# A change to a kernel

A Trainium2 kernel in raw Bass. Each change is traced through the code before it is run; then its result is given, and at the end why.

## The inputs

From the reference program:

~~~python
D_MODEL = 1024
BATCH = 1
SEQ = 256
DEPTH = 1
N_META = 16
RET_HEADS = 8
RET_QK_DIM = 128
RET_V_DIM = 128
RET_CHUNK = 128
ROPE_BASE = 10000.0
LRU_WIDTH = D_MODEL
LRU_BLOCKS = 4
LRU_BLOCK = LRU_WIDTH // LRU_BLOCKS
CONV_WIDTH = 4
LRU_C = 8.0
FFN_HIDDEN = ((8 * D_MODEL // 3 + 255) // 256) * 256
RET_QK = RET_HEADS * RET_QK_DIM
RET_V = RET_HEADS * RET_V_DIM
IN_COLS = 2 * RET_QK + 2 * RET_V + 2 * LRU_WIDTH + 2 * D_MODEL
NORM_EPS = 1e-6
CHUNK = 64
D_MIX = D_MODEL
D_MLSTM = D_MIX // 2
N_MLSTM_HEADS = 4
DH_MLSTM = D_MLSTM // N_MLSTM_HEADS
CONV_W = 4
D_GMLP = D_MIX - D_MLSTM
N_GMLP_GROUPS = 8
DG_GMLP = D_GMLP // N_GMLP_GROUPS
GMLP_BLOCK = 128
D_IN = 4 * D_MLSTM + 2 * N_MLSTM_HEADS + 2 * D_GMLP
N_EXPERT_GROUPS = 4
EXPERTS_PER_GROUP = 8
N_EXPERTS = N_EXPERT_GROUPS * EXPERTS_PER_GROUP
TOP_K = 2
D_FF_EXPERT = 512
MOE_BLOCK = 128
EPS = 1e-6
_drawn_inputs = setup_inputs
def setup_inputs(seed=0):
    out = dict(first_inputs(seed))
    for name, value in second_inputs(seed + 1).items():
        if name != "x":
            out[name + "_2"] = value
    return out
def setup_inputs(seed=0):
    import zlib
    import numpy as np
    out = dict(_drawn_inputs(seed))
    spreads = {}
    factors = {'lru_ba': 64.0,
     'lru_bx': 44.841,
     'b_igate_2': 64.0,
     'g_mlstm_out_2': 12.014,
     'g_gmlp_v_2': 49.28,
     'b_spatial_2': 64.0,
     'g_gmlp_out_2': 11.611,
     'b_router_group_2': 48.812,
     'b_router_expert_2': 24.703,
     'final_g_2': 8.382,
     'ffn_norm_w': 2.741,
     'norm2_g_2': 7.123}
    for name, (base, spread) in spreads.items():
        noise = np.random.default_rng([zlib.crc32(name.encode()), seed]).standard_normal(out[name].shape)
        drawn = base * np.exp(spread * noise) if base else spread * noise
        out[name] = __import__('jax').numpy.asarray(drawn.astype(out[name].dtype))
    for name, factor in factors.items():
        out[name] = (out[name] * factor).astype(out[name].dtype)
    return out
~~~

## The kernel

This version passes the check below. Parts that the changes do not touch are left out, as marked.

~~~python
from contextlib import ExitStack
import numpy as np
import concourse.bass as bass
from concourse import mybir
F32 = mybir.dt.float32
F32R = mybir.dt.float32r
ALU = mybir.AluOpType
ACT = mybir.ActivationFunctionType
AX = mybir.AxisListType
P = 128
D = 1024
KT = D // P
T = 256
NM = 16
TT = T + NM
# ... lines 16 to 31 left out
def tables():
    f = np.float32
    inv = (f(10000.0) ** (-np.arange(0, 128, 2, dtype=f) / f(128))).astype(f)
    ang = (np.arange(TT, dtype=f)[:, None] * inv[None, :]).astype(f)
    cos, sin = np.cos(ang).astype(f), np.sin(ang).astype(f)
    rot = np.zeros((P, 2, TT), f)
# ... lines 38 to 40 left out
    d = np.arange(TT)[None, :] - np.arange(P)[:, None]
# ... lines 42 to 65 left out
    return {
        "rot": rot.reshape(P, 2 * TT), "dec": dec.astype(f).reshape(P, H1 * TT),
# ... lines 68 to 121 left out
def build(nc, io, out):
    with ExitStack() as ctx:
# ... lines 124 to 128 left out
        R = sb("R", [P, NREG, RSZ])
        xm = R[0:NM, 3, 0:1024]
        RB = sb("RB", [P, TT])
# ... lines 132 to 140 left out
        with ExitStack() as cut:
# ... lines 142 to 144 left out
            ah, al = sbr("ah", [P, KT, TT]), sbr("al", [P, KT, TT])
# ... lines 146 to 160 left out
        def flat(v):
            return v.rearrange("p a b -> p (a b)")
# ... lines 163 to 168 left out
        square = flat(st[:, 2:4, :])
        lruT = R[:, 4, 0:8 * 275].rearrange("p (a b) -> p a b", a=8)
        rotC, rotS = st[:, 0, 0:TT], st[:, 1, 0:TT]
        vm = st[0:NM, 2:4, :].rearrange("p a b -> p (a b)")
        cT, rT, iT = reg(3, 8 * TT, 8), reg(8, 8 * TT, 8), reg(9, 8 * TT, 8)
        aT, tT = reg(4, 8 * TT, 8), reg(2, 8 * TT, 8)
        dec = reg(7)[:, 0:H1 * TT].rearrange("p (a b) -> p a b", a=H1)
        kT, qT, V = reg(1, 8 * TT, 8), reg(6, 2048, 8), reg(5, 2048, 2)
# ... lines 177 to 179 left out
        zf = iT[:, :, NM:TT]
# ... lines 181 to 197 left out
        XH = flat(al)[:, 0:2048].rearrange("p (a k q) -> p a k q", a=2, k=KT)
        XL = flat(bh).rearrange("p (a k q) -> p a k q", a=2, k=KT)
# ... lines 200 to 240 left out
        s_sa, s_sc, s_sqr = sem("scan_act"), sem("scan_dve"), sem("scan_sqrt")
# ... lines 242 to 433 left out
        def gpsimd(e):
# ... lines 435 to 445 left out
            for dst, src in (
                    (st[:, 0:2, 0:TT], io["rot"].rearrange("p (a b) -> p a b", a=2)),
# ... lines 448 to 457 left out
            e.dma_start(reg(7)[:, 0:H1 * TT], io["dec"]).then_inc(s_dec, 16)
# ... lines 459 to 493 left out
        def tensor(e):
# ... lines 495 to 519 left out
            def columns(name, q, x):
# ... lines 521 to 523 left out
                o = psum[b][:, at:at + TT - a]
# ... lines 525 to 527 left out
                for k in range(KT):
                    e.matmul(o, l[:, k, :], x[0][:, k, a:TT], start=k == 0, stop=False)
                    e.matmul(o, h[:, k, :], x[1][:, k, a:TT], start=False, stop=False)
                    t = e.matmul(o, h[:, k, :], x[0][:, k, a:TT], start=False, stop=k == KT - 1)
# ... lines 532 to 561 left out
            def lru_gates(k):
# ... lines 563 to 568 left out
                for x in range(2):
                    if k:
                        e.wait_ge(s_gate, 2 * (k - 1) + x + 1)
                    for c in range(2):
                        t = e.matmul(psum[6 + x][:, 0:TT], w_lru[:, x, g, c, j * P:(j + 1) * P], cT[:, 2 * g + c, :],
                                     start=c == 0, stop=c == 1)
                    t.then_inc(s_gm, 1)
            def scores(h):
# ... lines 577 to 583 left out
                e.matmul(psum[5][:, 0:128], kT[:, h, NM + P:TT], qT[:, h, P:2 * P], start=True, stop=True).then_inc(s_hs, 1)
# ... lines 585 to 667 left out
            def m_turn(half):
                e.wait_ge(s_m, 2 * half + 2)
                e.wait_ge(s_gl, 4)
                for g in range(2):
                    turn4((2, 5, 6, 7)[2 * half + g], GB, 4 * half + 2 * g).then_inc(s_mt, 1)
# ... lines 673 to 785 left out
            def ws_turn(half):
                e.wait_ge(s_spa, 16)
                if half == 0:
                    e.wait_ge(s_qc, 4)
                b = 6 + half
                for g in range(4):
                    t = turn(psum[b][:, g * P:(g + 1) * P], wsp[:, 4 * half + g, :], P)
# ... lines 793 to 816 left out
            def spatial(half):
                e.wait_ge(s_vn, 3)
                e.wait_ge(s_ws, 2)
                b = 6 + half
                for g in range(4 * half, 4 * half + 4):
# ... lines 822 to 824 left out
            def y_turn(half):
                if half:
# ... lines 827 to 831 left out
                for g in range(2):
                    turn4((2, 5)[g] if half else (6, 7)[g], Y, 4 * half + 2 * g).then_inc(s_yt, 1)
# ... lines 834 to 894 left out
            def experts(NQ):
                SEL, SELT, WCOL, XG, YH, YL, SW, HP, HT = expert_tiles()
# ... lines 897 to 1052 left out
            e.wait_ge(s_cf, 2)
            over = e.value_load(flag[0:1, 0:1], min_val=0, max_val=1)
            with e.If(over == 1):
                experts(PAIRS[0])
            with e.Else():
                experts(PAIRS[1])
        def expert_tiles():
            SW, WCOL = R[:, 3, 1536:2048].rearrange("p (i n) -> p i n", i=2), sml[:, 16:18]
            XG = [R[:, a, 0:2048].rearrange("p (k n) -> p k n", k=8) for a in (2, 5)]
            YH, YL = flat(bl)[:, 0:1024], flat(bl)[:, 1024:2048]
            HT = R[:, 3, 0:512].rearrange("p (k n) -> p k n", k=4)
            return sel2[:, :, :, :], selt[:, :, :], WCOL, XG, YH, YL, SW, tmpb[:, 0, :], HT
        def scalar(e):
            Copy = ACT.Copy
            def total(src, dst, m=P, w=D):
                return e.activation(square[0:m, 0:w], src, ACT.Square, accum_out=dst)
            state = [0]
            def hi():
                c = state[0]
                if c == len(pieces):
                    return
                state[0] += 1
                i, k, kn, n = pieces[c]
                if i == 0:
                    e.wait_ge(s_first[c], 16)
                elif c == PIECES[i][0]:
                    e.wait_ge(*ring_turn(i))
                if c >= NW:
                    e.wait_ge(s_mm, USED[c - NW])
                e.activation(cut_view(wh, c), ring_piece(c), Copy).then_inc(s_hi, 1)
            def two(g, dst, b, sem_in, sem_out):
                e.wait_ge(sem_in, g % 4 + 1)
                e.activation(dst, psum[b][:, :].rearrange("p (a b) -> p a b", a=2), Copy).then_inc(sem_out, 1)
            def norm_hi(k):
                e.wait_ge(s_nt, k + 1)
                e.activation(ah[:, k, :], psum[3 + k % 5][:, 0:TT], Copy, scale=pc("mix_norm_w", k)).then_inc(s_nh, 1)
            def x_hi(r, j0, b, dst, scale):
                e.wait_ge(s_nt, 8 * r + j0 + 2)
                for k in (j0, j0 + 1):
                    e.activation(dst[:, k, :], psum[b][:, (k - j0) * T:(k - j0 + 1) * T], Copy,
                                 scale=pc(scale, k)).then_inc(s_nh, 1)
            e.dma_start(prow[0][0:8, :], par_rows(first_cut[0])).then_inc(s_mix, 16)
            e.dma_start(desc, io["desc"]).then_inc(s_desc, 16)
            for name, page, at, n in cuts[0::2]:
                e.dma_start(prow[page][at:at + n, :], par_rows(name)).then_inc(s_par, 16)
            e.wait_ge(s_parT, 1)
            for k in range(4):
                norm_hi(k)
            for k in (4, 6):
                hi()
                norm_hi(k)
                norm_hi(k + 1)
            hi()
            for i in range(3):
                m = SPAN[i][1]
                if i:
                    e.wait_ge(s_sq, i)
                else:
                    e.wait_ge(s_xc[0], 48)
                    e.wait_ge(s_xc[1], 32)
                total(xm if i == 0 else X[:, i - 1, :], sml[0:m, i:i + 1], m).then_inc(s_sq, 1)
            def softplus(x):
                if x == 0:
                    e.wait_ge(s_spl, 1)
                    e.activation(tmp8, tmp8, ACT.Exp, scale=-1.0).then_inc(s_spa_, 1)
                else:
                    e.wait_ge(s_spl, 3)
                    e.activation(tmp8, tmp8, ACT.Ln).then_inc(s_spa_, 1)
            def lru_gates(k):
                for x, (o, bn) in enumerate(((rT, "lru_ba"), (iT, "lru_bx"))):
                    e.wait_ge(s_gm, 2 * k + x + 1)
                    e.activation(o[:, k, :], psum[6 + x][:, 0:TT], ACT.Sigmoid, bias=pc(bn, k)).then_inc(s_gate, 1)
            def v_out(c):
                for x, i in enumerate((1, 2, 0)):
                    m = SPAN[i][1]
                    e.wait_ge(s_mm, ACC[f"v{c}", i])
                    e.wait_ge(s_np, 3)
                    o = vm[:, c * 512:(c + 1) * 512] if i == 0 else V[:, i - 1, c * 512:(c + 1) * 512]
                    e.activation(o, psum[(3, 0)[c] + x][0:m, :], Copy, scale=sml[0:m, i:i + 1]).then_inc(s_ea, 1)
            def head_out(h):
# ... lines 1133 to 1139 stand in the diff
                    e.activation(st[:, i, 256:384], psum[b][:, i * P:(i + 1) * P], ACT.Square,
                                 accum_out=ssq[:, i, h:h + 1]).then_inc(s_hc, 1)
                e.activation(O[:, :, h * P:(h + 1) * P], psum[b][:, 0:2 * P].rearrange("p (a b) -> p a b", a=2),
                             Copy).then_inc(s_hc, 1)
            def gate_out(name, dst, c, func, scaled=False):
                b = PROJ[NAMES.index(name)][2]
                for i in (1, 2):
                    e.wait_ge(s_mm, ACC[name, i])
                    e.activation(dst[:, i - 1, c * 512:(c + 1) * 512], psum[b[i - 1]][:, :], func,
                                 scale=sml[:, i:i + 1] if scaled else 1.0).then_inc(s_ea, 1)
            def decays(half):
                e.wait_ge(s_gate, 8 * half + 8)
                e.wait_ge(s_conv, 32)
                e.wait_ge(s_spl, 6)
# ... lines 1154 to 1163 stand in the diff
            for q in range(4):
                if q >= 2:
                    softplus(q - 2)
                hi()
            for q in range(4):
                hi()
                lru_gates(2 * q)
                lru_gates(2 * q + 1)
                if q == 2:
                    decays(0)
            v_out(0)
            for q in range(4):
                hi()
                if q == 0:
                    decays(1)
                if q == 1:
                    roots(0)
                if q == 3:
                    roots(1)
            v_out(1)
            for q in range(16):
                hi()
# ... lines 1186 to 1192 stand in the diff
                if q >= 2:
                    head_out(q - 1)
            gate_out("gr1", GR, 1, ACT.Silu, True)
            for q in range(4):
                hi()
                if q in (1, 2):
                    head_out(q + 2)
            gate_out("gb0", GB, 0, ACT.Sigmoid, True)
            for q in range(4):
                hi()
                if q in (1, 2):
                    head_out(q + 4)
            gate_out("gb1", GB, 1, ACT.Sigmoid, True)
            def z_hi(k):
                e.wait_ge(s_zm, k + 1)
                e.activation(bh[:, k, :], zf[:, k, :], Copy).then_inc(s_zh, 1)
            def z_gelu(k):
                e.wait_ge(*OUT[f"lg{k // 4}", k % 4])
                e.activation(LG[:, k, :], LG[:, k, :], ACT.Gelu_apprx_tanh).then_inc(s_zg, 1)
            for k in range(KT):
                hi()
                if k == 0:
                    head_out(7)
                z_gelu(k)
                if k:
                    z_hi(k - 1)
            for q in range(4):
                hi()
                if q == 0:
                    z_hi(7)
            for q in range(4):
                hi()
            for q in range(4):
                if q == 1:
                    for g in range(4):
                        two(g, bh[:, 2 * g:2 * g + 2, :], (2, 5, 6, 7)[g], s_gt, s_gh)
                hi()
            e.wait_ge(s_ho, 8)
            gate_out("ga0", GA, 0, ACT.Sigmoid, True)
            for q in range(4):
                hi()
            gate_out("ga1", GA, 1, ACT.Sigmoid, True)
            for q in range(4):
                hi()
            for q in range(4):
                hi()
                if q == 2:
                    for g in range(2):
                        two(g, ah[:, 2 * g:2 * g + 2, 0:T], (2, 5, 6, 7)[g], s_mt, s_mh)
            for q in range(4):
                hi()
                if q == 0:
                    for g in range(2, 4):
                        two(g, ah[:, 2 * g:2 * g + 2, 0:T], (2, 5, 6, 7)[g], s_mt, s_mh)
            for q in range(4):
                hi()
                if q == 2:
                    x_hi(1, 0, 2, bh, "ffn_norm_w")
                    x_hi(1, 2, 5, bh, "ffn_norm_w")
            for i in (1, 2):
                e.wait_ge(*OUT["wo1", i])
                e.wait_ge(s_sq, 2 + i)
                total(X[:, i - 1, :], sml[:, i:i + 1]).then_inc(s_sq, 1)
            def hidden_hi(j):
                nk = (512 if j < 5 else 256) // P
                for i in (1, 2):
                    e.wait_ge(s_ft, 2 * j + i)
                    e.activation(ah[:, 4 * (j % 2):4 * (j % 2) + nk, (i - 1) * P:i * P],
                                 psum[1 + i][:, 0:nk * P].rearrange("p (a c) -> p a c", a=nk), Copy).then_inc(s_fh, 1)
            for j in range(7):
                n = 512 if j < 5 else 256
                if j < 6:
                    for q, _ in enumerate(pieces_of(f"g{j}")):
                        if j and q == 1:
                            hidden_hi(j - 1)
                        hi()
                        if j == 0 and q == 0:
                            x_hi(1, 4, 6, bh, "ffn_norm_w")
                            x_hi(1, 6, 7, bh, "ffn_norm_w")
                    if j == 0:
                        e.wait_ge(s_np, 4)
                    for i in (1, 2):
# ... lines 1275 to 1277 left out
                        e.activation(gates2(i)[:, 0:n], psum[i - 1][:, 0:n], ACT.Silu, scale=sml[:, i:i + 1]).then_inc(s_ea, 1)
# ... lines 1279 to 1296 left out
            for c in range(2):
# ... lines 1298 to 1307 left out
                e.activation(QK[:, 0, c * 512:(c + 1) * 512], psum[3 * c][:, :], Copy, scale=sml[:, 1:2]).then_inc(s_ea, 1)
            e.wait_ge(s_gif, 1)
            for i in range(2):
                t = e.activation(sml[:, 112 + 8 * i:120 + 8 * i], psum[2][:, 8 * i:8 * i + 8], Copy, scale=sml[:, 1 + i:2 + i])
# ... lines 1312 to 1316 left out
            e.activation(rows(2), rows(2), ACT.Exp, scale=-1.0).then_inc(s_ra, 1)
# ... lines 1318 to 1323 left out
            e.activation(rows(0), rows(0), ACT.Exp, scale=-1.0).then_inc(s_ra, 1)
# ... lines 1325 to 1330 left out
            e.activation(flat(cqT), flat(cqT), ACT.Silu).then_inc(s_cs, 1)
# ... lines 1332 to 1342 left out
            for i in (1, 2):
                e.wait_ge(s_mm, ACC["vm", i])
                e.activation(VE[:, i - 1, :, 0:128], psum[i - 1][:, :].rearrange("p (h d) -> p h d", h=4),
                             Copy, scale=sml[:, i:i + 1]).then_inc(s_ea, 1)
# ... lines 1347 to 1350 left out
            def y_hi(g, j0, b):
                e.wait_ge(s_yt, g + 1)
                for j in (j0, j0 + 1):
                    s_ = pc("g_mlstm_out_2", j) if j < 4 else pc("g_gmlp_out_2", j - 4)
                    t = e.activation(ah[:, j, 0:T], psum[b][:, (j - j0) * 256:(j - j0 + 1) * 256], Copy, scale=s_)
# ... lines 1356 to 1373 left out
            for i in range(2):
                e.activation(XH[:, i], X8[:, i], Copy, scale=sml[:, 1 + i:2 + i]).then_inc(s_xh, 1)
# ... lines 1376 to 1380 left out
            def experts(NQ):
                SEL, SELT, WCOL, XG, YH, YL, SW, HP, HT = expert_tiles()
                NG = NQ // 2
                def gather_out(g, kk):
# ... lines 1385 to 1387 left out
                    for k in (2 * kk, 2 * kk + 1):
                        t = e.activation(XG[g % 2][:, k, :], psum[2][:, (k % 2) * 256:(k % 2 + 1) * 256], Copy,
                                         scale=g2rows[:, k:k + 1])
                    t.then_inc(s_xga, 1)
                for p in range(NQ):
# ... lines 1393 to 1406 left out
                    for n in range(2):
                        e.wait_ge(s_ch, 6 * p + 5 + n if p == NQ - 1 else 6 * p + 6)
                        e.activation(YH[:, n * 512:(n + 1) * 512], psum[3 - n][:, :], Copy,
                                     scale=WCOL[:, p % 2:p % 2 + 1]).then_inc(s_ypa, 1)
# ... lines 1411 to 1421 left out
        def vector(e):
            mult, add, sub = ALU.mult, ALU.add, ALU.subtract
            state = [0]
            def lo():
                c = state[0]
                if c == len(pieces):
                    return
                state[0] += 1
                i, k, kn, n = pieces[c]
                e.wait_ge(s_hi, c + 1)
                e.tensor_tensor(cut_view(wl, c), ring_piece(c), cut_view(wh, c), sub).then_inc(s_lo, 1)
            def two(g, dst, src, b, sem_in, sem_out):
                e.wait_ge(sem_in, g + 1)
                e.tensor_tensor(dst, psum[b][:, :].rearrange("p (a b) -> p a b", a=2), src, sub).then_inc(sem_out, 1)
            def mean(v, n):
                return e.tensor_scalar(v, v, 1.0 / n, EPS, mult, add)
            def norm_lo(k):
                e.wait_ge(s_nh, k + 1)
                e.scalar_tensor_tensor(al[:, k, :], psum[3 + k % 5][:, 0:TT], pc("mix_norm_w", k), ah[:, k, :], mult,
                                       sub).then_inc(s_nl, 1)
            def x_lo(r, j0, b, scale):
                e.wait_ge(s_nh, 8 * r + j0 + 2)
                for k in (j0, j0 + 1):
                    e.scalar_tensor_tensor(bl[:, k, :], psum[b][:, (k - j0) * T:(k - j0 + 1) * T], pc(scale, k), bh[:, k, :],
                                           mult, sub).then_inc(s_nl, 1)
            e.wait_ge(s_part, 1)
            e.tensor_copy(par[:, 0:8], psum[7][:, 0:8]).then_inc(s_parT, 1)
            e.wait_ge(s_parT, 1)
            for k in range(4):
                norm_lo(k)
            for k in (4, 6):
                lo()
                norm_lo(k)
                norm_lo(k + 1)
            lo()
            for i in range(3):
                v = sml[0:SPAN[i][1], i:i + 1]
                e.wait_ge(s_sq, i + 1)
                mean(v, D).then_inc(s_nv, 1)
            e.memset(lruT[:, :, 0:3], 0.0).then_inc(s_lpad, 1)
            lam = par[:, col["lru_lambda"]:col["lru_lambda"] + 8]
            def parameters():
                e.wait_ge(s_part, 2)
                e.tensor_copy(par[:, 8:128 + n_page2], psum[7][:, 0:120 + n_page2]).then_inc(s_parT, 1)
                e.wait_ge(s_parT, 2)
                e.tensor_tensor(par[:, P + n_page2:P + n_page2 + 8], par[:, col["final_norm_w"]:col["final_norm_w"] + 8],
                                par[:, col["norm1_g_2"]:col["norm1_g_2"] + 8], mult).then_inc(s_parT, 1)
            def softplus(x):
                if x == 0:
                    e.scalar_tensor_tensor(tmp8, lam, -1.0, lam, mult, ALU.max).then_inc(s_spl, 1)
                if x == 1:
                    e.wait_ge(s_spa_, 1)
                    e.tensor_scalar(tmp8, tmp8, 1.0, None, add).then_inc(s_spl, 1)
                    e.tensor_scalar(ttt, lam, -1.0, 0.0, mult, ALU.max).then_inc(s_spl, 1)
                if x == 2:
                    e.wait_ge(s_spa_, 2)
                    e.wait_ge(s_spl, 3)
                    e.tensor_tensor(ttt, ttt, tmp8, add).then_inc(s_spl, 1)
                    e.wait_ge(s_spl, 4)
                    e.tensor_scalar(spl, ttt, 8.0, None, mult).then_inc(s_spl, 1)
                    e.tensor_scalar(nspl, ttt, -8.0, None, mult).then_inc(s_spl, 1)
            def scales_wide():
                e.wait_ge(s_np, 3)
                for i in range(3):
                    m = SPAN[i][1]
                    e.tensor_copy(tmpb[0:m, 0, i * P:(i + 1) * P], sml[0:m, i:i + 1].broadcast_to([m, P])).then_inc(s_rbc, 1)
            def scales_rows():
                e.wait_ge(s_rbt, 1)
                e.tensor_copy(RB[:, :], psum[6][:, 0:TT]).then_inc(s_rb, 1)
                e.wait_ge(s_rb, 1)
            def rot_scale():
                e.wait_ge(s_c, 144)
                for v in (rotC, rotS):
                    e.tensor_tensor(v, v, RB[:, :], mult).then_inc(s_rots, 1)
            def lin_out(k):
                n = f"lru{k // 4}"
                b = PROJ[NAMES.index(n)][2][k % 4]
                e.wait_ge(s_mm, ACC[n, k % 4])
                e.tensor_tensor(lruT[:, k, 3:275], psum[b][:, 0:TT], RB[:, :], mult).then_inc(s_ev, 1)
            def conv(k):
                e.wait_ge(*OUT[f"lru{k // 4}", k % 4])
                if k == 0:
                    e.wait_ge(s_lpad, 1)
                    e.wait_ge(s_parT, 2)
                    e.wait_ge(s_sq, 3)
                e.tensor_scalar(cT[:, k, :], lruT[:, k, 0:TT], pc("conv_w", k), pc("conv_b", k), mult, add).then_inc(s_conv, 1)
                for j in range(1, 4):
                    e.wait_ge(s_conv, 4 * k + j)
                    e.scalar_tensor_tensor(cT[:, k, :], lruT[:, k, j:j + TT], pc("conv_w", 8 * j + k), cT[:, k, :], mult,
                                           add).then_inc(s_conv, 1)
# ... lines 1512 to 1529 stand in the diff
                e.tensor_tensor_scan(iT[:, k, :], aT[:, k, :], iT[:, k, :], 0.0, mult, add).then_inc(s_sc, 1)
            def rotate(name, q):
                h = 4 * int(name[1]) + q
                b = PROJ[NAMES.index(name)][2][q]
                if name[0] == "q":
                    n, o = 2, qT[:, h - 1:h + 1, :]
                    x, w = (v.rearrange("p (h t) -> p h t", h=2) for v in (psum[b][:, :], tmpb[:, h // 2 % 2, :]))
                    c, s = (v[:, NM:TT].unsqueeze(1).broadcast_to([P, 2, T]) for v in (rotC, rotS))
                else:
                    o, x, w, c, s = kT[:, h, :], psum[b][:, 0:TT], tmpb[:, h % 2, 0:TT], rotC, rotS
                if name == "q0" and q == 1:
                    e.wait_ge(s_rots, 2)
                    e.wait_ge(s_gm, 16)
                e.wait_ge(s_mm, ACC[name, q])
                e.tensor_tensor(o, x, c, mult)
                e.tensor_tensor(w[0:64], x[64:P], s[64:P], mult)
                e.tensor_tensor(w[64:P], x[0:64], s[0:64], mult).then_inc(s_ev, 1)
                e.wait_ge(*OUT[name, q])
                e.tensor_tensor(o, o, w, add).then_inc(s_qk, 1)
            def decay(h):
                s = h % 2
                if h == 0:
                    e.wait_ge(s_dec, 16)
                e.wait_ge(s_hs, 2 * h + 1)
                if h >= 2:
                    e.wait_ge(s_ho, h - 1)
                e.tensor_tensor(st[0:NM, s, 0:256], psum[2][0:NM, 0:256], dec[0:NM, h, NM:TT], mult)
                e.tensor_tensor(tmpb[:, s, 0:256], psum[2][:, 256:512], dec[:, h, 0:256], mult)
                e.wait_ge(s_hs, 2 * h + 2)
                e.tensor_tensor(tmpb[:, s, 256:384], psum[5][:, 0:128], dec[:, h, 0:128], mult).then_inc(s_hd, 1)
            lo()
            scales_wide()
            lo()
            parameters()
            softplus(0)
            lo()
            scales_rows()
            lin_out(0)
            conv(0)
            lo()
            for k in range(1, 5):
                lin_out(k)
                conv(k)
                lo()
                if k >= 3:
                    softplus(k - 2)
            lin_out(5)
            conv(5)
            lo()
            lin_out(6)
            conv(6)
            lin_out(7)
            conv(7)
            lo()
            lo()
            rot_scale()
# ... lines 1586 to 1623 stand in the diff
            lo()
            lo()
            lo()
            decay(0)
            lo()
            decay(1)
            for q in range(4):
                lo()
                if q >= 2:
                    decay(q)
            for q in range(4):
                lo()
                if q in (1, 2):
                    decay(q + 3)
            for q in range(4):
                lo()
                if q in (1, 2):
                    decay(q + 5)
            def z_scale(k):
                n = f"lg{k // 4}"
                b = PROJ[NAMES.index(n)][2][k % 4]
                e.wait_ge(s_mm, ACC[n, k % 4])
                e.tensor_tensor(LG[:, k, :], psum[b][:, 0:T], RB[:, NM:TT], mult).then_inc(s_ev, 1)
# ... lines 1647 to 1653 stand in the diff
                e.tensor_tensor(bl[:, k, :], zf[:, k, :], bh[:, k, :], sub).then_inc(s_zl, 1)
            def o_norm(i):
                if i == 0:
                    e.wait_ge(s_hc, 24)
                    mean(sml[:, 48:64], 128).then_inc(s_on, 1)
                    e.wait_ge(s_op, 1)
                    for c in range(2):
                        e.wait_ge(*OUT[f"gr{c}", 2])
                o3 = O[:, i, :].rearrange("p (h d) -> p h d", h=8)
                e.tensor_tensor(o3, o3, ssq[:, i, :].unsqueeze(2).broadcast_to([P, 8, P]), mult).then_inc(s_og, 1)
                e.wait_ge(s_og, 2 * i + 1)
                e.tensor_tensor(GR[:, i, :], GR[:, i, :], O[:, i, :], mult).then_inc(s_og, 1)
            for k in range(KT):
                lo()
                z_scale(k)
                if k:
                    z_product(k - 1)
                if k > 1:
                    z_lo(k - 2)
            for q in range(4):
                lo()
                if q == 0:
                    z_product(7)
                    z_lo(6)
                if q == 1:
                    z_lo(7)
            o_norm(0)
            def lru_branch(c):
                for i in (1, 2):
                    v = GB[:, i - 1, c * 512:(c + 1) * 512]
                    e.wait_ge(*OUT[f"gb{c}", i])
                    e.wait_ge(s_mm, ACC[f"bl{c}", i])
                    b = PROJ[NAMES.index(f"bl{c}")][2][i - 1]
                    e.tensor_tensor(v, v, psum[b][:, :], mult).then_inc(s_ev, 1)
            lru_branch(0)
            lo()
            lo()
            o_norm(1)
            lo()
            lo()
            lru_branch(1)
            lo()
            for g in range(4):
                two(g, bl[:, 2 * g:2 * g + 2, :], bh[:, 2 * g:2 * g + 2, :], (2, 5, 6, 7)[g], s_gh, s_gl)
            for q in range(3):
                lo()
            for q in range(4):
                lo()
            def ret_branch(c):
                for i in (1, 2):
                    v, g = (y[:, i - 1, c * 512:(c + 1) * 512] for y in (GB, GA))
                    e.wait_ge(*OUT[f"ga{c}", i])
                    e.wait_ge(s_mm, ACC[f"br{c}", i])
                    e.tensor_tensor(g, g, psum[i - 1 + 3 * c][:, :], mult).then_inc(s_ev, 1)
                    e.wait_ge(*OUT[f"br{c}", i])
                    e.tensor_tensor(v, v, g, add).then_inc(s_m, 1)
            def residual(name, c):
                for i in (1, 2):
                    v = X[:, i - 1, c * 512:(c + 1) * 512]
                    e.wait_ge(s_mm, ACC[name, i])
                    e.tensor_tensor(v, v, psum[i - 1 + 3 * c][:, :], add).then_inc(s_ev, 1)
            for q in range(4):
                lo()
            ret_branch(0)
            for q in range(4):
                lo()
                if q == 2:
                    for g in range(2):
                        two(g, al[:, 2 * g:2 * g + 2, 0:T], ah[:, 2 * g:2 * g + 2, 0:T], (2, 5, 6, 7)[g], s_mh, s_ml)
            ret_branch(1)
            for q in range(4):
                lo()
                if q == 0:
                    for g in range(2, 4):
                        two(g, al[:, 2 * g:2 * g + 2, 0:T], ah[:, 2 * g:2 * g + 2, 0:T], (2, 5, 6, 7)[g], s_mh, s_ml)
            residual("wo0", 0)
            for q in range(4):
                lo()
                if q == 2:
                    x_lo(1, 0, 2, "ffn_norm_w")
# ... lines 1734 to 1851 left out
            def ws_mask(half):
                e.wait_ge(s_wt, half + 1)
                e.tensor_tensor(WS[:, 4 * half:4 * half + 4, :], psum[6 + half][:, :].rearrange("p (g t) -> p g t", g=4),
# ... lines 1855 to 1888 left out
            def m_scale(h):
# ... lines 1890 to 1898 left out
                e.reciprocal(dd, dd).then_inc(s_my, 1)
# ... lines 1900 to 1903 left out
            def gated(half):
                e.wait_ge(s_sp, half + 1)
                e.wait_ge(*OUT["ug", 2])
                for g in range(4 * half, 4 * half + 4):
                    e.scalar_tensor_tensor(Y[:, :, 512 + g * 64:512 + (g + 1) * 64],
                                           psum[6 + half][:, (g % 4) * P:(g % 4 + 1) * P].rearrange("p (n c) -> p n c", n=2),
                                           pc("b_spatial_2", g), UG[:, :, g * 64:(g + 1) * 64], add, mult).then_inc(s_gy, 1)
            def squares(half, sums, n, at):
                v = Y[:, :, 512 * half:512 * half + 512]
# ... lines 1913 to 1917 left out
            def normed(half, sums, n):
                g_ = 512 // n
                for i in range(2):
                    v = Y[:, i, 512 * half:512 * half + 512].rearrange("p (g c) -> p g c", g=g_)
# ... lines 1922 to 2046 left out
            SEL, SELT, WCOL, XG, YH, YL, SW, HP, HT = expert_tiles()
# ... lines 2048 to 2102 left out
            e.reciprocal(both(4), both(4)).then_inc(s_rw, 1)
            e.reciprocal(both(12), both(12)).then_inc(s_rw, 1)
# ... lines 2105 to 2191 left out
~~~

## The check

Each version is built for the chip and then run in the instruction-level simulator with its race detector on. The run must end, and the outputs must be finite and agree with the reference within bounds. A version can fail by a data race, a semaphore race, a deadlock, NaN or inf, wrong values, a read of memory that it has not written, or a refusal by the build. The simulator fills memory that was never written with NaN and refuses most reads of bytes that still belong to an earlier tile. The race detector takes semaphore waits and drains, with what follows from them, as order. Queue order serves between TensorE's matmuls and transposes, except in the row-tile case below; on another engine it does not order a compute instruction's write after an earlier compute instruction's read, whatever the distance. It also counts as data races, when nothing orders them, two engines on one PSUM bank and 32-partition quadrant, reads included; two matmuls from different row tiles of one tiling mode into one bank and quadrant; and two Pool instructions in which different Q7 cores both read or both write the same 16 partitions, the cores being counted from each operand's start partition. A wait on an engine's compute instruction covers its earlier compute instructions. Most reads of SBUF or PSUM bytes last written under another tensor's name are refused, padding included.

## Change 1, to the kernel above

~~~diff
--- before.py
+++ after.py
@@ -1133,7 +1133,7 @@
                 b = 6 + h % 2
                 e.wait_ge(s_ho, h + 1)
                 if h == 0:
-                    e.wait_ge(s_sc, 20)
+                    e.wait_ge(s_sc, 14)
                 for i in range(2):
                     if h:
                         e.wait_ge(s_hc, 3 * h)
@@ -1154,10 +1154,13 @@
                 for k in range(4 * half, 4 * half + 4):
                     e.activation(aT[:, k, :], rT[:, k, :], ACT.Exp, scale=nspl[:, k:k + 1]).then_inc(s_sa, 1)
                     e.activation(tT[:, k, :], rT[:, k, :], ACT.Tanh, scale=spl[:, k:k + 1]).then_inc(s_sa, 1)
+                e.wait_ge(s_sa, 9 * half + 8)
+                e.activation(flat(rT[:, 4 * half:4 * half + 4, :]), flat(aT[:, 4 * half:4 * half + 4, :]),
+                             ACT.Square).then_inc(s_sa, 1)
             def roots(half):
-                e.wait_ge(s_sc, 5 * half + 5)
-                e.activation(flat(tT[:, 4 * half:4 * half + 4, :]), flat(rT[:, 4 * half:4 * half + 4, :]), ACT.Sqrt,
-                             scale=2.0).then_inc(s_sqr, 1)
+                e.wait_ge(s_sc, 3 * half + 1)
+                e.activation(flat(tT[:, 4 * half:4 * half + 4, :]), flat(rT[:, 4 * half:4 * half + 4, :]),
+                             ACT.Sqrt).then_inc(s_sqr, 1)
             for q in range(4):
                 hi()
             e.wait_ge(s_parT, 3)
@@ -1186,7 +1189,7 @@
             for q in range(4):
                 hi()
             head_out(0)
-            e.wait_ge(s_sc, 20)
+            e.wait_ge(s_sc, 14)
             gate_out("gr0", GR, 0, ACT.Silu, True)
             for q in range(4):
                 hi()
@@ -1512,18 +1515,12 @@
             def half(v, h):
                 return v[:, 4 * h:4 * h + 4, :].rearrange("p a b -> p (a b)")
             def scan1(h):
-                e.wait_ge(s_sa, 8 * h + 8)
-                e.tensor_scalar(half(rT, h), half(tT, h), 1.0, None, add).then_inc(s_sc, 1)
+                e.wait_ge(s_sa, 9 * h + 9)
+                e.scalar_tensor_tensor(half(rT, h), half(rT, h), 1.0, half(tT, h), add, mult).then_inc(s_sc, 1)
                 e.tensor_tensor(half(iT, h), half(iT, h), half(cT, h), mult).then_inc(s_sc, 1)
-            def scan2(h, z, after):
-                v = half(rT, h)[:, z * 2 * TT:(z + 1) * 2 * TT]
-                e.wait_ge(s_sc, after)
-                e.reciprocal(v, v).then_inc(s_sc, 1)
-            def scan3(h, after):
-                e.wait_ge(s_sc, after)
-                e.tensor_tensor(half(rT, h), half(rT, h), half(tT, h), mult).then_inc(s_sc, 1)
             def scan4(h):
                 e.wait_ge(s_sqr, h + 1)
+                e.wait_ge(s_sc, 3 * h + 2)
                 e.tensor_tensor(half(iT, h), half(iT, h), half(tT, h), mult).then_inc(s_sc, 1)
             def scan5(k, after):
                 e.wait_ge(s_sc, after)
@@ -1586,38 +1583,32 @@
             lo()
             scan1(0)
             lo()
-            scan2(0, 0, 1)
-            scan2(0, 1, 1)
-            lo()
-            scan3(0, 4)
+            lo()
+            scan4(0)
             scan1(1)
             lo()
-            scan2(1, 0, 6)
-            scan2(1, 1, 6)
-            scan3(1, 9)
-            lo()
-            scan4(0)
-            lo()
-            scan5(0, 11)
-            scan5(1, 11)
+            scan5(0, 3)
+            scan5(1, 3)
+            lo()
+            scan5(2, 3)
+            scan5(3, 3)
+            lo()
+            scan4(1)
             lo()
             rotate("q0", 1)
             lo()
-            scan5(2, 11)
-            scan5(3, 11)
+            scan5(4, 10)
+            scan5(5, 10)
             lo()
             rotate("q0", 3)
             lo()
-            scan4(1)
+            scan5(6, 10)
+            scan5(7, 10)
             lo()
             rotate("q1", 1)
             lo()
-            scan5(4, 16)
-            scan5(5, 16)
             lo()
             rotate("q1", 3)
-            scan5(6, 16)
-            scan5(7, 16)
             for q in range(8):
                 lo()
                 rotate(f"k{q // 4}", q % 4)
@@ -1647,7 +1638,7 @@
             def z_product(k):
                 e.wait_ge(s_zg, k + 1)
                 if k == 0:
-                    e.wait_ge(s_sc, 20)
+                    e.wait_ge(s_sc, 14)
                 e.tensor_tensor(zf[:, k, :], LG[:, k, :], zf[:, k, :], mult).then_inc(s_zm, 1)
             def z_lo(k):
                 e.wait_ge(s_zh, k + 1)
~~~

### Trace

1. Hunks in order.
- `head_out`: the h == 0 wait on `s_sc` goes from 20 to 14.
- `decays`: a wait on `s_sa`, then a ScalarE Square from `aT` into `rT` (half of 8 blocks, 4*272 = 1088 columns), one more `s_sa` increment per half.
- `roots`: wait is now `3 * half + 1`, and `scale=2.0` is dropped; it reads `rT`, writes `tT`, increments `s_sqr`.
- Before `gate_out("gr0", ...)`: 20 to 14.
- `scan1`: waits `9 * h + 9`; the first op becomes a `scalar_tensor_tensor` over `rT`, `tT`. `scan2` and `scan3` go. `scan4` gains a wait `3 * h + 2`.
- VectorE schedule: the scans are reordered among the `lo()` calls, with new `after` values 3 and 10.
- `z_product`: 20 to 14.

2. Arithmetic. With s = `spl`*r, `nspl` is -8*ttt and `spl` is 8*ttt, so `aT` = exp(-s) and `tT` = tanh(s). The old path gave sqrt(2 * t/(1+t)). Since tanh(s) = (1-e^-2s)/(1+e^-2s), 2t/(1+t) = 1-e^-2s. The new path gives (a²+1)*t = (1+e^-2s)*tanh(s) = 1-e^-2s. The two are equal, so dropping `scale=2.0` is right. The operand order of `scalar_tensor_tensor(out, in0, 1.0, in1, add, mult)` follows `conv`: (in0 op0 scalar) op1 in1, so (rT+1)*tT. Neither factor is negative for s ≥ 0, a² is at most about 1, and no cancellation is introduced. The root gets no NaN from this.

3. `s_sa` counts. `decays(0)`: four Exp and Tanh pairs give 1..8; the wait is 9*0+8 = 8; Square gives 9. `decays(1)`: 10..17; the wait is 9+8 = 17; Square gives 18. The new Square reads `aT` just written on the same engine, and overwrites `rT`, which Exp and Tanh read. Is either hazard left to queue order? No: the wait for all eight completions precedes it. `scan1(0)` waits 9 and `scan1(1)` waits 18, both the Square's own increment. The first VectorE op therefore sees a² in `rT` and the tanh in `tT`.

4. `s_sc` counts, all increments on VectorE, in printed order:
- `scan1(0)`: 1 (rT half 0), 2 (iT*cT half 0).
- `scan4(0)`: 3.
- `scan1(1)`: 4 and 5.
- `scan5(0)` to `scan5(3)`: 6, 7, 8, 9.
- `scan4(1)`: 10.
- `scan5(4)` to `scan5(7)`: 11, 12, 13, 14.

The total 14 agrees with the three changed waits.

5. Consumers of these values. `roots(0)` waits 1: rT half 0 is final and the same instruction was the last reader of tT half 0, so Sqrt may overwrite tT. `roots(1)` waits 3+1 = 4: the first op of `scan1(1)`, which is the corresponding one. `scan4(0)` waits `s_sqr` 1 and `s_sc` 2, the iT product. `scan4(1)` waits `s_sqr` 2 and `s_sc` 3+2 = 5, the half 1 product. Before, `scan4` had no such `s_sc` wait, being covered through `roots`; now `roots` waits only for the product's predecessor, and the added wait covers the gap.

6. `scan5(0..3, 3)` waits on `scan4(0)` at 3. `scan5(4..7, 10)` waits on `scan4(1)` at 10. A middle case, k = 2: it reads aT block 2 (Exp, covered by the `s_sa` 9 wait) and iT block 2 (`scan4(0)`). Last, k = 7: aT block 7 is covered by `s_sa` 18. Square only reads aT, so it has no write to conflict with.

7. Inputs to the iT product. The cT writes finish at `s_conv` 32, which ScalarE awaits in `decays`; VectorE inherits that through `s_sa`. iT half h comes from Sigmoid; `decays` waits `s_gate` 8h+8, so the same chain covers it. aT lies in region 4 over `lruT`; `s_conv` 32 precedes the first Exp, so the conv reads are past. The new order puts nothing earlier than that.

8. Can VectorE block before ScalarE reaches `roots`? Count conversions. ScalarE: 3 at the start, 4 before the `s_parT` 3 wait (7), 4 with softplus (11), 4 with gates (15; `decays(0)` after the 14th). The next loop: 16 then `decays(1)`, 17 then `roots(0)`, 18, 19 then `roots(1)`, then `v_out(1)`.
VectorE: 3 at the start, then 4, 5, 6, 7, 8 to 11 in the k loop, 12, 13, 14, `rot_scale`, then 15 and `scan1(0)`, 16, 17, `scan4(0)`, `scan1(1)`, 18, two scans, 19, two scans, 20, `scan4(1)`, 21, `rotate("q0", 1)`.

9. `scan1(0)` follows `lo` 15, which needs `hi` 15; `decays(0)` came after `hi` 14 in ScalarE's queue. `scan4(0)` follows `lo` 17, which needs `hi` 17; `roots(0)` is ScalarE's next work and needs only `s_sc` 1, already issued. `scan1(1)` needs `decays(1)`, queued before `hi` 17. `scan4(1)` follows `lo` 20, which needs `hi` 20, queued after `roots(1)`; so `roots(1)` is already issued by then, and its `s_sc` 4 came before `lo` 18. Could `hi` 18 or 19 stall on a used piece that needs VectorE? VectorE's own path from `scan4(0)` through `scan1(1)` to `lo` 18 waits on nothing past `roots(0)`, and there is no wait on `roots(1)` until `hi` 20 is done. No cycle closes.

10. Number of `lo()` calls. Old hunk up to `rotate("q0", 1)`: 15 to 21. New: also 15 to 21. Then 22, 23 before `rotate("q0", 3)`, 24, 25 before `rotate("q1", 1)`, 26, 27 before `rotate("q1", 3)` in both. The pieces still pair with the rotations.

11. Overlap with moved work. The scans use regions 2, 3, 4, 8, 9; the rotations use 1 and 6, `tmpb`, and the first two rows of `st`. Disjoint, so moving `scan5(4..7)` ahead of the rotations creates no hazard. The moved scans touch no PSUM bank.

12. Later reuse. `head_out(0)` and `gate_out("gr0")` wait 14, the last scan. That covers `scan4(1)`, hence `s_sqr` 2 and every `rT` and `tT` reader. `z_product(0)` waits 14 before zf is read. Removing `scan2` and `scan3` removes no wait that another printed consumer used: `roots` was the only one, and it has been renumbered.

13. Operand legality. Both tensor inputs of the new `scalar_tensor_tensor` start at partition 0 in SBUF, so the Trainium skill's VectorE hazard of inputs in different quadrants does not arise. Square is SBUF to SBUF with an immediate scale. Its function differs from its neighbours; the ScalarE page says a back-end pass places a table load before an activation that needs one. Only time is at stake.

14. Other waits on `s_sc` or `s_sa` could stand in omitted Pool, TensorE or later lines; the printed text cannot settle it. A stale threshold of 20 there would hang, but none is shown.

15. Weighing: the riskiest new access is `scan4` reading iT now that `roots` waits for less; `e.wait_ge(s_sc, 3 * h + 2)` closes it. The second is Square over `rT`, closed by `e.wait_ge(s_sa, 9 * half + 8)`. Counts, algebra and progress all close, so the forecast is a pass, with omitted waiters the remaining doubt.

Verdict before the run: it passes the check (chance of passing: 91 in 100).

### Result

The version passed the check. It also gave the right result on a Trainium2 chip.

## Why change 1 passed

A near version failed with a data race:

~~~text
RaceCondition: Single-core race (core 0)
READ(R) without proper synchronization with prior op WRITE(R) which is DVE instruction #84, but this READ is only synchronized with DVE instructions through #83.
Prior Instruction I-4153 : DVE TensorTensor out=[dt.float32@R_set+19800:[[22000, 128], [1, 1088]]] in=[dt.float32@R_set+19800:[[22000, 128], [1, 1088]], dt.float32@R_set+6600:[[22000, 128], [1, 1088]]] op=AluOpType.mult  update:S[scan_dve]++1
[cut]
~~~

From that version to this one:

~~~diff
--- before.py
+++ after.py
@@ -1521,4 +1521,5 @@
             def scan4(h):
                 e.wait_ge(s_sqr, h + 1)
+                e.wait_ge(s_sc, 3 * h + 2)
                 e.tensor_tensor(half(iT, h), half(iT, h), half(tT, h), mult).then_inc(s_sc, 1)
             def scan5(k, after):
~~~

The weakest point is the second operation of `scan1`, iT times cT, which `scan4` reads back on the same engine. `roots` now waits `3 * half + 1`, so for half 0 the value 1 covers only the `scalar_tensor_tensor` and not the product, which is increment 2. `s_sqr` 1 therefore carries VectorE's order only up to the first operation. The added `e.wait_ge(s_sc, 3 * h + 2)` waits for 2, and for half 1 it waits for 5 where `roots(1)` waits for 4.

The near version lacks that line. Its message gives a prior write at offset 19800 (9 * 2200, iT) reading 6600 (3 * 2200, cT), 1088 columns, updating `scan_dve`. That is the product in `scan1(0)`. The read was ordered through #83, likely the `scalar_tensor_tensor`, but not through #84. The reader is not named; it is likely `scan4(0)`.

The rule comes from the check and the message: off TensorE, order counts only through waits or drains, even between two VectorE instructions. The Trainium skill's VectorE page also says a same-engine read-after-write needs a semaphore, though it measured that one intervening operation removes the stale read, and `lo()` calls stand between here.

In the kernel before the change, `roots` waited `5 * half + 5`, past both operations, so `scan4` was covered through `s_sqr`. It was also covered on VectorE itself: `scan3(0, 4)` and `scan3(1, 9)` stood before the two `scan4` calls, and their waits for 4 and 9 passed the products at 2 and 7. The change takes away both covers.

The trace in hindsight. The forecast was right, and by the real cause. Step 5 decided it, with the counts of step 4: it saw that `roots` now waits only for the product's predecessor and that `3 * h + 2` fills the gap; step 15 named this the riskiest access. Step 12 is wrong in one sentence: removing `scan3` did remove a wait that a printed consumer used, since its `e.wait_ge(s_sc, after)` had also covered the product for `scan4`; step 5 likewise names only the cover through `roots`. The added wait replaces both, so the forecast is unharmed. The recount agrees: 9 and 18 on `s_sa`, 14 on `s_sc`, and `lo` 15 to 21 in both orders. Step 14 rested on left-out lines; the simulator's pass shows that no omitted waiter hangs there. Step 9 also leaned on the waits inside `hi()` whose values (`ring_turn`, `USED`) are left out, and the run likewise ended. Step 11 took region placement from the printed `reg` indices, with the definition of `reg` left out; the message confirms iT at 19800 and cT at 6600.

To carry over. When a relay through another engine is made to wait for an earlier count, check every instruction that relied on the old, later count for its own engine's earlier writes, and see that each now has a wait covering them.
